# A change to a kernel

A Trainium2 kernel in raw Bass. Each change is traced through the code before it is run; then its result is given, and at the end why.

## The inputs

From the reference program:

~~~python
D_MODEL = 1024
BATCH = 1
SEQ = 1024
DEPTH = 1
DEC_BATCH = 1
DEC_SEQ = 1024
PAST_LEN = 128
N_META = 16
GRID_W = 64
Q_BLOCK = 128
ROPE_BASE = 10000.0
NORM_EPS = 1e-6
GQA_HEADS = D_MODEL // 128
GQA_KV_HEADS = GQA_HEADS // 4
GQA_HEAD_DIM = 64
MLA_HEADS = D_MODEL // 128
MLA_NOPE_DIM = 64
MLA_ROPE_DIM = 32
MLA_V_DIM = 64
MLA_Q_RANK = 3 * D_MODEL // 8
MLA_KV_RANK = D_MODEL // 4
N_EXPERTS = 16
CAPACITY_FACTOR = 2
EXPERT_FF = D_MODEL // 2
IN_SPLIT_SIZES = (
    GQA_HEADS * GQA_HEAD_DIM,
    GQA_KV_HEADS * GQA_HEAD_DIM,
    GQA_KV_HEADS * GQA_HEAD_DIM,
    MLA_Q_RANK,
    MLA_KV_RANK,
    MLA_ROPE_DIM,
    2 * D_MODEL,
)
IN_COLS = int(sum(IN_SPLIT_SIZES))
IN_SPLIT_IDX = tuple(int(i) for i in np.cumsum(IN_SPLIT_SIZES)[:-1])
kernel_name = 'hybrid_gqa_mla_ec_encoder'
_drawn_inputs = setup_inputs
def setup_inputs(seed: int = 0) -> dict:
    key = jax.random.key(seed)
    ks = jax.random.split(key, 24)
    f32 = jnp.float32
    def nrm(k, shape, scale):
        return jax.random.normal(k, shape, f32) * scale
    def gain(k, shape):
        return 1.0 + 0.05 * jax.random.normal(k, shape, f32)
    Dp = DEPTH
    return {
        'x_prompt': nrm(ks[0], (BATCH, SEQ, D_MODEL), 1.0),
        'x_sample': nrm(ks[1], (DEC_BATCH, DEC_SEQ, D_MODEL), 1.0),
        'meta_tokens': nrm(ks[2], (N_META, D_MODEL), 1.0),
        'attn_norm': gain(ks[3], (Dp, D_MODEL)),
        'w_in': nrm(ks[4], (Dp, D_MODEL, IN_COLS), D_MODEL ** -0.5),
        'gqa_q_norm': gain(ks[5], (Dp, GQA_HEAD_DIM)),
        'gqa_k_norm': gain(ks[6], (Dp, GQA_HEAD_DIM)),
        'mla_q_norm': gain(ks[7], (Dp, MLA_Q_RANK)),
        'mla_kv_norm': gain(ks[8], (Dp, MLA_KV_RANK)),
        'mla_w_uq': nrm(ks[9], (Dp, MLA_Q_RANK, MLA_HEADS * (MLA_NOPE_DIM + MLA_ROPE_DIM)), MLA_Q_RANK ** -0.5),
        'mla_w_ukv': nrm(ks[10], (Dp, MLA_KV_RANK, MLA_HEADS * (MLA_NOPE_DIM + MLA_V_DIM)), MLA_KV_RANK ** -0.5),
        'w_o_gqa': nrm(ks[11], (Dp, GQA_HEADS * GQA_HEAD_DIM, D_MODEL), (GQA_HEADS * GQA_HEAD_DIM) ** -0.5),
        'w_o_mla': nrm(ks[12], (Dp, MLA_HEADS * MLA_V_DIM, D_MODEL), (MLA_HEADS * MLA_V_DIM) ** -0.5),
        'w_out': nrm(ks[13], (Dp, D_MODEL, D_MODEL), D_MODEL ** -0.5),
        'ffn_norm': gain(ks[14], (Dp, D_MODEL)),
        'w_router': nrm(ks[15], (Dp, D_MODEL, N_EXPERTS), D_MODEL ** -0.5),
        'w_gate': nrm(ks[16], (Dp, N_EXPERTS, D_MODEL, EXPERT_FF), D_MODEL ** -0.5),
        'w_up': nrm(ks[17], (Dp, N_EXPERTS, D_MODEL, EXPERT_FF), D_MODEL ** -0.5),
        'w_down': nrm(ks[18], (Dp, N_EXPERTS, EXPERT_FF, D_MODEL), EXPERT_FF ** -0.5),
        'final_norm': gain(ks[19], (D_MODEL,)),
    }
def setup_inputs(seed=0):
    import zlib
    import numpy as np
    out = dict(_drawn_inputs(seed))
    spreads = {}
    factors = {'meta_tokens': 5.247,
     'attn_norm': 6.429,
     'gqa_q_norm': 8.0,
     'gqa_k_norm': 8.0,
     'mla_q_norm': 8.0,
     'mla_kv_norm': 6.921,
     'ffn_norm': 8.0}
    for name, (base, spread) in spreads.items():
        noise = np.random.default_rng([zlib.crc32(name.encode()), seed]).standard_normal(out[name].shape)
        drawn = base * np.exp(spread * noise) if base else spread * noise
        out[name] = __import__('jax').numpy.asarray(drawn.astype(out[name].dtype))
    for name, factor in factors.items():
        out[name] = (out[name] * factor).astype(out[name].dtype)
    return out
~~~

## The kernel

This version passes the check below. Parts that the changes do not touch are left out, as marked.

~~~python
import math
from contextlib import ExitStack
import concourse.bass as bass
from concourse import mybir
F32 = mybir.dt.float32
F32R = mybir.dt.float32r
I32 = mybir.dt.int32
U32 = mybir.dt.uint32
ALU = mybir.AluOpType
ACT = mybir.ActivationFunctionType
AX_X = mybir.AxisListType.X
AX_XY = mybir.AxisListType.XY
P = 128
D = 1024
DK = D // P
GROUPS = 2
SEQ = 1024
META = 16
TOK = SEQ + META
XCH = SEQ // P
STEPS = GROUPS * XCH + 1
DOUBLES = XCH // 2
EPS = 1e-6
HEADS = 8
KV = 2
# ... lines 26 to 29 left out
VD = 64
# ... lines 31 to 35 left out
TOKEN_COLS = KR0 + ROT
# ... lines 37 to 42 left out
HALF_CAP = CAP // 2
FK = FF // P
SLABS = FK + 2
SLAB = 2 * DK * P
RAW = 3
EARLY = 2 * (DK + 2 * (HEADS * HD // P)) * (TOK // 2)
QUADS = HEADS // KV
G_Q = QUADS * TOK
M_AT = 32
M_COPIES = 3
M_ROWS = 2 * M_AT + META
KEYS = SEQ + M_COPIES * M_AT
GQA_UNITS = GROUPS * KV
UNITS = [(0, g, kv) for g in range(GROUPS) for kv in range(KV)] + [(1, g, h) for h in range(HEADS) for g in range(GROUPS)]
RAW_UQ, RAW_UKV, LAT0 = 0, QRK * HEADS * QK_M, QRK * HEADS * QK_M + KVRK * D
def rows_of(s):
    return META if isinstance(s, int) and s == STEPS - 1 else P
class Chain:
    def __init__(self, eng, sem, per_step, s):
        self.eng, self.sem, self.per_step, self.s, self.n = eng, sem, per_step, s, 0
    def __call__(self, ins):
# ... lines 64 to 66 left out
    def end(self):
        assert self.n == self.per_step, (self.n, self.per_step)
def rsqrt(dve, link, v, mean, y, a):
    link(dve.tensor_scalar(v, mean, EPS, None, ALU.add))
    link(dve.tensor_scalar(y.bitcast(I32), v.bitcast(I32), 1, None, ALU.logical_shift_right))
    link(dve.tensor_scalar(y.bitcast(I32), y.bitcast(I32), -1.0, float(MAGIC), ALU.mult, ALU.add))
    for _ in range(NEWTON):
        link(dve.tensor_tensor(a, y, y, ALU.mult))
        link(dve.scalar_tensor_tensor(a, a, -0.5, v, ALU.mult, ALU.mult))
        link(dve.scalar_tensor_tensor(y, a, 1.5, y, ALU.add, ALU.mult))
# ... lines 77 to 101 left out
        o_t=t("o_t", [2, 2, GROUPS, HEADS * HD, TOK]),
# ... lines 103 to 108 left out
class Region:
    def __init__(self, nc, ctx, name, words):
        self.nc, self.base, self.words = nc, (nc.sbuf_base + 31) // 32 * 32, words
        ctx.enter_context(nc.sbuf_tensor(name, [P, words], F32))
    def at(self, word, name, shape, dt=F32):
        assert word + math.prod(shape[1:]) <= self.words
        return self.nc.alloc_sbuf_tensor_at(name, shape, dt, offset=self.base + 4 * word)
class Units:
    def __init__(self, nc, ctx, q0):
# ... lines 118 to 121 left out
        self.qk_loaded = [nc.alloc_semaphore("t_qk_loaded0"), nc.alloc_semaphore("t_qk_loaded1")]
        self.v_loaded = [nc.alloc_semaphore("t_v_loaded0"), nc.alloc_semaphore("t_v_loaded1")]
# ... lines 124 to 131 left out
    def load_qk(self, sp, scr, u):
# ... lines 133 to 135 left out
        if mla:
            half = slice(h % 2 * NOPE, h % 2 * NOPE + NOPE)
            turned = slice(h % 4 * ROT, h % 4 * ROT + ROT)
            for part in range(2):
                meta = k[0:QK_M, p, part, SEQ:KEYS].rearrange("p (c n) -> p c n", n=M_AT)[:, :, 0:META].bitcast(F32)
                for which, tile in enumerate((q[0:QK_M, part * TOK:(part + 1) * TOK], k[0:QK_M, p, part, :])):
                    sp.dma_start(tile[0:NOPE, 0:SEQ].bitcast(F32).rearrange("p (i n) -> p i n", n=2 * P),
                                 scr["mqk_x"][part, g, :, half, which, h // 2, :].rearrange("i p n -> p i n")).then_inc(loaded, 16)
# ... lines 144 to 167 left out
        for at in (0, M_AT):
# ... lines 169 to 172 left out
    def prepare(self, pool, ready):
        for p in range(2):
            pool.memset(self.v[:, p, XCH, :].bitcast(F32), 0.0).then_inc(ready, 1)
            pool.memset(self.v[:, p, 0:XCH, 2 * VD:2 * VD + 1].bitcast(F32), 1.0).then_inc(ready, 1)
# ... lines 177 to 179 left out
        for p in range(2):
# ... lines 181 to 184 left out
            for at in (0, M_AT):
                pool.wait_ge(ready, done)
                pool.memset(self.v[at:at + META, p, XCH, 2 * VD:2 * VD + 1].bitcast(F32), 1.0).then_inc(ready, 1)
                done += 1
    PREPARED = 16
class LatentLoads:
    def __init__(self, nc, early):
# ... lines 192 to 194 left out
        self.weights_loaded = nc.alloc_semaphore("l_weights_loaded")
        self.loaded = [nc.alloc_semaphore("l_loaded0"), nc.alloc_semaphore("l_loaded1")]
# ... lines 197 to 204 left out
class MixLoads:
    WIDE = TOK // 2
    NB = 2
    W = WIDE // NB
# ... lines 209 to 214 stand in the diff
        self.spare = q0.at(2 * self.HALF_K * P, "c_raw_out", [P, D])
        self.out_hi = early.at(0, "r_w_hi", [P, DK, D], F32R)
        self.out_lo = early.at(DK * D, "r_w_lo", [P, DK, D], F32R)
# ... lines 218 to 223 stand in the diff
        for part in range(2):
            if k == 0:
                tiles, src = slice(0, DK), scr["hn_t"][part, g, :, :, cols]
            else:
                tiles = slice(DK + (k - 1) * self.OK, DK + k * self.OK)
                src = scr["o_t"][k - 1, part, g, :, cols].rearrange("(k p) n -> p k n", p=P)
            sp.dma_start(tile[:, part, tiles, b * self.W:(b + 1) * self.W].bitcast(F32), src)\
                .then_inc(self.tokens_loaded[t % 2][b][k], 16)
    def load_piece(self, sp, io, m, mixer):
        sp.dma_start(self.raw[:, mixer, 0:DK, :],
                     io["w_in"][0, :, bass.ds(self.GATES + mixer * D + m * P, P)].rearrange("(k p) n -> p k n", p=P))\
            .then_inc(self.piece_loaded[mixer], 16)
        sp.dma_start(self.raw[:, mixer, DK:, :],
                     io["w_o_mla" if mixer else "w_o_gqa"][0, :, bass.ds(m * P, P)].rearrange("(k p) n -> p k n", p=P))\
            .then_inc(self.piece_loaded[mixer], 16)
class ResidualLoads:
    def __init__(self, nc, late):
        self.mt0 = late.at(0, "r_mt0", [P, 2, DK, P], F32R)
        self.loaded = [nc.alloc_semaphore("r_loaded0"), nc.alloc_semaphore("r_loaded1")]
# ... lines 243 to 277 left out
def steps(eng, body, before, after, left=0):
    first, last = (after + 3) // 2 * 2, (STEPS - 1 - before) // 2 * 2
# ... lines 280 to 282 left out
        for parity in range(2):
# ... lines 284 to 302 left out
def split_product(pe, out_of, k_tiles, hi_of, lo_of, w_hi, w_lo, spans, k_ready=None, between=None):
# ... lines 304 to 313 left out
def project(nc, io, scr, block, ident, early, ahead, passed):
    N = STEPS
    STAGED = 4
    sp_passed, pool_passed = passed
    with ExitStack() as ctx:
        def sb(name, shape, dt=F32):
            return ctx.enter_context(nc.sbuf_tensor("a_" + name, shape, dt))
        def sem(name):
            return nc.alloc_semaphore("a_" + name)
        at = 0
        raw, at = early.at(at, "a_raw", [P, STAGED, TOKEN_COLS]), at + STAGED * TOKEN_COLS
        proj, at = early.at(at, "a_proj", [P, 2, TOKEN_COLS]), at + 2 * TOKEN_COLS
        hn_hi, at = early.at(at, "a_hn_hi", [P, 2, DK, P], F32R), at + 2 * D
        hn_lo, at = early.at(at, "a_hn_lo", [P, 2, DK, P], F32R), at + 2 * D
        x, at = early.at(at, "a_x", [P, 2, D]), at + 2 * D
        turned, at = early.at(at, "a_turned", [P, HEADS + KV, 2, HD]), at + (HEADS + KV) * 2 * HD
        assert at <= EARLY and LAT0 + 2 * (QRK + KVRK) * P <= STAGED * TOKEN_COLS
        w_hi, w_lo = sb("w_hi", [P, DK, TOKEN_COLS], F32R), sb("w_lo", [P, DK, TOKEN_COLS], F32R)
# ... lines 332 to 346 left out
        acc = ctx.enter_context(nc.psum_tensor("a_acc", [P, 4, 512], F32))
# ... lines 348 to 351 left out
        piece_loaded = [sem(f"piece_loaded{k}") for k in range(STAGED)]
        piece_hi, piece_lo = sem("piece_hi"), sem("piece_lo")
# ... lines 354 to 362 left out
        STORES = 16 * 7
        CONSTS = 16 * 6
        rest = {}
# ... lines 366 to 371 left out
        def store_projected(eng, s, gg, g, cols, r):
            eng.dma_start(scr["gq_t"][gg, :, :, cols].rearrange("h p n -> p h n"),
                          q_st[:, :, 0:r].bitcast(F32)).then_inc(qkv_stored, 16)
            for part, tile in enumerate((kc_hi, kc_lo)):
                eng.dma_start(scr["gk_t"][part, gg, :, :, cols].rearrange("h p n -> p h n"),
                              tile[:, 0:KV, 0:r].bitcast(F32)).then_inc(qkv_stored, 16)
# ... lines 378 to 381 left out
        def _(sp):
# ... lines 383 to 403 left out
            def body(j, parity):
# ... lines 405 to 413 left out
                if valid(s):
                    groups, cols = place(s, g)
# ... lines 416 to 422 left out
                if valid(s):
                    groups, cols = place(s, g)
# ... lines 425 to 548 left out
        def _(dve):
# ... lines 550 to 569 left out
            def body(j, parity, parts=(0, 1, 2)):
# ... lines 571 to 575 left out
                if has_heads and 0 in parts:
# ... lines 577 to 588 left out
                    cols = slice(0, 13 if has_input else 12)
# ... lines 590 to 672 left out
    return dict(rest=rest, multiplied=(proj_filled, N), evacuated=[(proj_act, N), (proj_dve, N)], head_sums=(post_chain, (N - 1) * POST_LINKS + 1),
                used_table=(post_done, N - 1), turned=(tp_lo, fill("kcT", N - 1, 0)[0] + 1),
                stored=lambda steps_done: (qkv_stored, STORES * steps_done),
                inputs_stored=[(hn_stored[0], 32 * ((N + 1) // 2 + 1)), (hn_stored[1], 32 * (N // 2))])
def latents(nc, io, scr, block, ident, early, ahead, projected, first_units, pads_ready, passed):
    N = GROUPS * DOUBLES + 1
    PAIRS = HEADS // 2
    WIDE = 2 * P
    LATS = QRK + KVRK
    sp_passed, pool_passed = passed
    with ExitStack() as ctx:
        def sb(name, shape, dt=F32):
            return ctx.enter_context(nc.sbuf_tensor("l_" + name, shape, dt))
        def sem(name):
            return nc.alloc_semaphore("l_" + name)
# ... lines 688 to 697 left out
        lat_hi, lat_lo, raw = [None, None], [None, None], [ahead.lat0, None]
        lat_hi[0], lat_lo[0] = sb("lat_hi0", [P, LATS, WIDE], F32R), sb("lat_lo0", [P, LATS, WIDE], F32R)
        raw[1] = sb("lat1", [P, 2, LATS, P])
# ... lines 701 to 706 left out
        at = 0
        table, at = spare.at(at, "l_table", [P, XCH, 2 * ROT]), at + XCH * 2 * ROT
        meta_table, at = spare.at(at, "l_meta_table", [META, 2 * ROT]), at + 2 * ROT
        rot, at = spare.at(at, "l_rot", [P, 2, HEADS, ROT]), at + 2 * HEADS * ROT
        rot_a, at = spare.at(at, "l_rot_a", [P, 2, HEADS, ROT]), at + 2 * HEADS * ROT
        rot_b, at = spare.at(at, "l_rot_b", [P, 2, HEADS, ROT]), at + 2 * HEADS * ROT
        r_lo = [spare.at(at + p * 2 * WIDE, f"l_r_lo{p}", [P, 2, WIDE], F32R) for p in range(2)]
        acc = ctx.enter_context(nc.psum_tensor("l_acc", [P, 8, 512], F32))
# ... lines 715 to 717 left out
        piece_hi, piece_lo = sem("piece_hi"), sem("piece_lo")
# ... lines 719 to 724 left out
        stored, mv_stored = [sem("stored0"), sem("stored1")], [sem("mv_stored0"), sem("mv_stored1")]
        r_stored = [sem("r_stored0"), sem("r_stored1")]
        STORES = 16 * 4
# ... lines 728 to 822 left out
                    projected["rest"]["tensor"]()
# ... lines 824 to 973 left out
def grouped_attention(nc, io, scr, block, held, ident, queries_done, latents_done, latents_landed):
    PER = 3
    RING = 3
    WIDE = PER * P
# ... lines 978 to 983 left out
    BLOCKS = N // PER
# ... lines 985 to 1016 left out
    with ExitStack() as ctx:
        def sb(name, shape, dt=F32):
            return ctx.enter_context(nc.sbuf_tensor("t_" + name, shape, dt))
        def sem(name):
            return nc.alloc_semaphore("t_" + name)
# ... lines 1022 to 1037 left out
        stored = [sem("stored0"), sem("stored1")]
# ... lines 1039 to 1073 left out
        rest = {}
# ... lines 1075 to 1107 left out
        def _(pe):
# ... lines 1109 to 1188 left out
            PARTS = [[0, 1], [2, 3, 4], [5, 6, 7, XCH]]
# ... lines 1190 to 1277 left out
        def _(dve):
# ... lines 1279 to 1303 left out
            def lo(n):
                b, i, r = n // PER, n % PER, rows(n)
                for half in range(2):
# ... lines 1307 to 1312 left out
                    dve.tensor_tensor(pt_lo[span], tp[:, f % RING, :].rearrange("p (t n) -> p t n", t=4)[:, :, 0:r],
                                      pt_hi[span].bitcast(F32), ALU.subtract).then_inc(tp_lo, 1)
# ... lines 1315 to 1338 left out
        def _(pool):
# ... lines 1340 to 1351 left out
            def biases(n):
# ... lines 1353 to 1358 left out
                pool.tensor_scalar(bias[0:r, b % 2, i:i + 1], peak[0:r, b % 2, i:i + 1], meta_max[0:r, b % 2, i:i + 1], -1.0,
                                   ALU.max, ALU.mult).then_inc(bias_done, 1)
# ... lines 1361 to 1387 left out
            def split_hi(b):
                w = width(b)
                if b >= 2:
                    pool.wait_ge(stored[b % 2], stored_after[b - 2])
                pool.wait_ge(scaled, b + 1)
                pool.tensor_copy(out_hi[:, b % 2, 0:w], summed[:, b % 2, 0:w]).then_inc(out_hi_done, 1)
            def split_lo(b):
                w = width(b)
                pool.wait_ge(out_hi_done, b + 1)
                pool.tensor_tensor(out_lo[:, b % 2, 0:w], summed[:, b % 2, 0:w], out_hi[:, b % 2, 0:w].bitcast(F32),
                                   ALU.subtract).then_inc(out_done, 1)
# ... lines 1399 to 1417 left out
            def finish():
                for b in (BLOCKS - 2, BLOCKS - 1):
# ... lines 1420 to 1422 left out
            rest["gpsimd"] = finish
    return dict(rest=rest, scored=[(s_filled, N), (tp_filled, number["meta_scores", BLOCKS - 1] + 1)], exponentials=(exp_done, N),
                banks=[(tp_lo, x_until[-1]), (tp_act, number["scales", BLOCKS - 1] + 1)], multiplied=(o_filled, BLOCKS),
                summed=(o_summed, BLOCKS), split=(out_done, BLOCKS), stored=[(stored[p], store_total[p]) for p in range(2)])
def latent_attention(nc, io, scr, block, held, ident, grouped, pads_ready, mix_loads):
# ... lines 1428 to 1432 left out
    BLOCKS = 3
    N_UNITS = len(UNITS) - GQA_UNITS
    NB = BLOCKS * N_UNITS
# ... lines 1436 to 1442 stand in the diff
    SPREAD = TOK // 16
    ones_ready = (pads_ready, held.PREPARED + 2)
    def tile_of(t):
        return t // TILES, t % TILES
    def place_of(b):
        unit, third = b // BLOCKS, b % BLOCKS
        return unit % 2, third, slice(STARTS[third], STARTS[third] + WIDTHS[third]), WIDTHS[third]
    def chunk(b, c):
        _, third, cols, w = place_of(b)
        r = min(ROWS, w - c * ROWS)
        return cols.start + c * ROWS, r
    def groups_until(t):
        b, kk = tile_of(t)
        return GROUPS_OF * b + kk // 2
    def ring_slot(t):
        b, kk = tile_of(t)
        return (PAIRS * b + kk // 2) % RING, kk % 2
    def pair_before(t):
        b, kk = tile_of(t)
# ... lines 1462 to 1467 left out
        b, kk = tile_of(t)
        if kk in MAXIMA_AT:
# ... lines 1470 to 1473 left out
    with ExitStack() as ctx:
        def sb(name, shape, dt=F32):
            return ctx.enter_context(nc.sbuf_tensor("n_" + name, shape, dt))
        def sem(name):
            return nc.alloc_semaphore("n_" + name)
        q, k, v = held.q, held.k, held.v
        row_max = held.row_max
        sums = sb("sums", [VD + 1, 2, TOK])
        factor = sb("factor", [VD, TOK])
        o_hi, o_lo = sb("o_hi", [VD, TOK], F32R), sb("o_lo", [VD, TOK], F32R)
# ... lines 1484 to 1494 left out
        relayed, inverse_done = sem("relayed"), sem("inverse_done")
        out_chain, stored = sem("out_chain"), sem("stored")
        TOTAL, INVERSE, FACTOR, RELAYS = 16, 32, 48, 48
# ... lines 1498 to 1504 stand in the diff
                    if n == 0:
                        for done, value in grouped["scored"]:
                            sp.wait_ge(done, value)
                    else:
# ... lines 1509 to 1514 stand in the diff
                    held.load_v(sp, scr, u + 1)
# ... lines 1516 to 1527 stand in the diff
        @block.tensor
        def _(pe):
            def maxima(b, c):
                p, third, _, _ = place_of(b)
                at, r = chunk(b, c)
                if c == 0 and third == 0:
                    u = GQA_UNITS + b // BLOCKS
                    pe.wait_ge(held.qk_loaded[u % 2], held.qk_after[u])
                if b == 0 and c == 0:
                    pe.wait_ge(*grouped["exponentials"])
# ... lines 1538 to 1549 left out
            def scores(t):
                b, kk = tile_of(t)
                p, third, cols, w = place_of(b)
# ... lines 1553 to 1561 left out
                pe.matmul(out, k[0:QK_M + 1, p, 0, keys], q[p][0:QK_M + 1, cols], start=False, stop=True).then_inc(st_filled, 1)
            def values(t):
# ... lines 1564 to 1576 left out
                at, which = ring_slot(t)
# ... lines 1578 to 1583 left out
                grouped["rest"]["tensor"](part)
# ... lines 1585 to 1590 left out
            for t in range(NT + LAG):
# ... lines 1592 to 1598 left out
                if t == LAG:
                    pe.wait_ge(*grouped["summed"])
# ... lines 1601 to 1603 left out
        def _(act):
# ... lines 1605 to 1613 left out
            def hi(t):
# ... lines 1615 to 1618 left out
                if kk == XCH:
                    at_least(act, multiplied, TILES * (b - 1))
                    act.copy(p_meta[:, b % 2, 0:w], exps[0:M_ROWS, group % EXPS, 0, 0:w]).then_inc(hi_done, 1)
# ... lines 1622 to 1625 left out
                act.copy(p_hi[:, ring_slot(t)[0], :, 0:w], exps[:, group % EXPS, :, 0:w]).then_inc(hi_done, 1)
            def max_row(b):
                p, _, cols, w = place_of(b)
                act.wait_ge(row_filled, b + 1)
                act.copy(q[p][QK_M:QK_M + 1, cols], row_ps[0:1, 0:w]).then_inc(row_done, 1)
            def evacuate(b):
                p, third, cols, w = place_of(b)
                act.wait_ge(multiplied, TILES * (b + 1))
                if b == 0:
                    act.wait_ge(*grouped["split"])
# ... lines 1636 to 1641 stand in the diff
                b, kk = tile_of(t)
                exponential(t)
                if kk == 7 and b + 1 < NB:
                    max_row(b + 1)
                if kk >= 2 and kk % 2 == 0:
                    hi(t - 1)
                if kk == 0 and b >= 1:
# ... lines 1649 to 1655 stand in the diff
            dve.reciprocal(inverse[:, :], total[:, :]).then_inc(inverse_done, 1)
        @block.vector
        def _(dve):
            def peaks(b, c):
# ... lines 1660 to 1664 left out
            def lo(t):
# ... lines 1666 to 1669 left out
                if kk == XCH:
                    out = p_meta[M_AT:M_AT + META, b % 2, 0:w]
                    dve.tensor_tensor(out, exps[M_AT:M_AT + META, group % EXPS, 0, 0:w], out.bitcast(F32), ALU.subtract)\
                        .then_inc(lo_done, 1)
                    return
                at = ring_slot(t)[0]
                dve.tensor_tensor(p_lo[:, at, :, 0:w], exps[:, group % EXPS, :, 0:w], p_hi[:, at, :, 0:w].bitcast(F32),
                                  ALU.subtract).then_inc(lo_done, 1)
# ... lines 1678 to 1683 stand in the diff
            grouped["rest"]["vector"]()
            for t in range(NT):
                b, kk = tile_of(t)
                for ahead, c in chunks_at(t):
                    peaks(ahead, c)
                if kk >= 2 and kk % 2 == 0:
# ... lines 1690 to 1698 stand in the diff
                pool.wait_ge(done, value)
            for p in range(2):
                pool.memset(k[QK_M:QK_M + 1, p, 0, 0:TOK].bitcast(F32), -1.0).then_inc(ones_ready[0], 1)
                pool.wait_ge(ones_ready[0], held.PREPARED + 1 + p)
            grouped["rest"]["gpsimd"]()
            for landed, value in grouped["stored"]:
                pool.wait_ge(landed, value)
            for n in range(N_UNITS):
                _, g, h = UNITS[GQA_UNITS + n]
                p = n % 2
                pool.wait_ge(evacuated, BLOCKS * (n + 1))
                pool.dma_start(total[:, :], sums[VD:VD + 1, p, :].rearrange("o (a c) -> o a c", c=16)).then_inc(relayed, 16)
                pool.wait_ge(inverse_done, n + 1)
                pool.dma_start(scr["inverse_t"][n, :].rearrange("(a c) -> a c", c=16), inverse[:, :]).then_inc(relayed, 16)
# ... lines 1713 to 1724 stand in the diff
            pool.wait_ge(stored, 32 * N_UNITS)
    return dict(invert_last=invert_last, front_banks=[(max_done, 3 * NB), (row_done, NB)], back_banks=[(exp_done, NT), (evacuated, NB)],
                stored=(stored, 32 * N_UNITS))
def mix(nc, io, scr, block, loads, attended, w_out, residual_loads, passed):
    WIDE, NB, W, OK, HALF_K = loads.WIDE, loads.NB, loads.W, loads.OK, loads.HALF_K
    sp_passed = passed[0]
    with ExitStack() as ctx:
        def sb(name, shape, dt=F32):
            return ctx.enter_context(nc.sbuf_tensor("c_" + name, shape, dt))
        def sem(name):
# ... lines 1735 to 1748 stand in the diff
        stored = sem("stored")
        PASSES = GROUPS * 2
        def units(eng, body):
            body(0, 0, 0)
# ... lines 1753 to 1758 left out
        def _(sp):
            def load_pieces(t, m):
                for mixer in range(2):
                    n = 2 * (DK * t + m) + mixer
                    wait_alone(sp, piece_lo, n - 1, sp_passed)
                    loads.load_piece(sp, io, m, mixer)
            def load_out(k):
# ... lines 1766 to 1772 stand in the diff
                    wait_alone(sp, lo_done, NB * (n + 1), sp_passed)
                    for part, tile in enumerate((out_hi, out_lo)):
                        sp.dma_start(scr["mix_t"][part, t // 2, :, bass.ds(m, 1), (t % 2) * WIDE:(t % 2 + 1) * WIDE]
                                     .rearrange("p o n -> p (o n)"), tile[:, :].bitcast(F32)).then_inc(stored, 16)
                for m in range(DK if t == PASSES - 1 else 3):
                    if (t > 0 or m > 0) and m + 1 < DK:
                        load_pieces(t, m + 1)
# ... lines 1780 to 1786 stand in the diff
                        if m == DK - 1:
                            sp.wait_ge(piece_lo, 2 * DK * PASSES)
                            sp.wait_ge(stored, 32 * DK)
                            residual_loads.load_mixed(sp, scr, 0)
# ... lines 1791 to 1797 left out
            sp.wait_ge(stored, 32 * DK * PASSES)
        @block.tensor
        def _(pe):
            def body(t, m, parity):
                n = DK * t + m
                for b in range(NB):
                    pe.wait_ge(tokens_loaded[t % 2][b][0], 32 * (t // 2 + 1))
                    cols = slice(b * W, (b + 1) * W)
                    at_least(pe, prod_done, NB * n + b - 1)
                    if t == 0 and isinstance(m, int) and m == 0:
                        for done, value in attended["front_banks" if b == 0 else "back_banks"]:
                            pe.wait_ge(done, value)
                    for mixer in range(2):
                        if b == 0:
# ... lines 1812 to 1825 stand in the diff
            units(pe, body)
        @block.scalar
        def _(act):
            def split_pieces(t, m, parity):
# ... lines 1830 to 1836 stand in the diff
                at_least(act, prod_done, n)
                act.activation(gate[:, :, :], acc[:, b, 0:2, 0:W], ACT.Sigmoid).then_inc(gates_done, 1)
            def hi(t, m, b):
                n = NB * (DK * t + m) + b
# ... lines 1841 to 1847 stand in the diff
                        at_least(act, acc_filled, NB * (DK * t + m))
                        split_pieces(t, m + 1, 1 - parity)
                    elif t + 1 < PASSES:
                        act.wait_ge(acc_filled, NB * (DK * t + m))
                        split_pieces(t + 1, 0, 0)
                    for b in range(NB):
                        gates(t, m, b)
                        hi(t, m, b)
                    if t == PASSES - 1:
                        act.wait_ge(out_loaded, 16 * (m + 1))
                        act.copy(w_out[0][:, m, :], loads.spare[:, :]).then_inc(out_split_hi, 1)
# ... lines 1859 to 1869 left out
                    body(DK - 1, 1, True)
        @block.vector
        def _(dve):
            def split_pieces(t, m, parity):
# ... lines 1874 to 1881 stand in the diff
                dve.tensor_tensor(prod[:, :, :], gate[:, :, :], acc[:, b, 2:4, 0:W], ALU.mult).then_inc(prod_done, 1)
                dve.wait_ge(prod_done, n + 1)
                at_least(dve, hi_done, n)
                dve.tensor_tensor(mixed[:, :], prod[:, 0, :], prod[:, 1, :], ALU.add).then_inc(sum_done, 1)
# ... lines 1886 to 1892 stand in the diff
                    if not last:
                        split_pieces(t, m + 1, 1 - parity)
                    elif t + 1 < PASSES:
                        split_pieces(t + 1, 0, 0)
                    for b in range(NB):
                        combine(t, m, b)
                    if t == PASSES - 1:
                        dve.wait_ge(out_split_hi, m + 1)
                        dve.tensor_tensor(w_out[1][:, m, :], loads.spare[:, :], w_out[0][:, m, :].bitcast(F32),
                                          ALU.subtract).then_inc(out_split_lo, 1)
# ... lines 1903 to 1916 left out
def residual(nc, io, scr, block, ident, w_out, loads, mixed_done, passed):
# ... lines 1918 to 1920 left out
    with ExitStack() as ctx:
        def sb(name, shape, dt=F32):
            return ctx.enter_context(nc.sbuf_tensor("r_" + name, shape, dt))
        def sem(name):
            return nc.alloc_semaphore("r_" + name)
        w_hi, w_lo = w_out
# ... lines 1927 to 1938 left out
        acc = ctx.enter_context(nc.psum_tensor("r_acc", [P, 2, D], F32))
        tp = ctx.enter_context(nc.psum_tensor("r_tp", [P, DK, P], F32))
        lg = ctx.enter_context(nc.psum_tensor("r_lg", [P, 512], F32))
        at = ctx.enter_context(nc.psum_tensor("r_at", [E, 512], F32))
        gain_loaded, router_loaded = sem("gain_loaded"), sem("router_loaded")
        pe_passed = sem("pe_passed")
        loaded, x_loaded = loads.loaded, [sem("x_loaded0"), sem("x_loaded1")]
# ... lines 1946 to 1949 left out
        stored, aff_stored = [sem("stored0"), sem("stored1")], [sem("aff_stored0"), sem("aff_stored1")]
# ... lines 1951 to 1958 left out
        def _(sp):
            def load(s, g):
# ... lines 1961 to 1967 left out
                else:
                    cols = bass.ds(tile_index(s, g) * P, P)
# ... lines 1970 to 1979 left out
            def body(j, parity):
# ... lines 1981 to 1984 left out
                if valid(s):
                    r = rows(s)
                    wait_alone(sp, h_done, s + 1, sp_passed)
                    sp.dma_start(scr["h_rows"][row_range(s, g), :], h[0:r, g, :]).then_inc(stored[g], 16)
                    wait_alone(sp, t_done, s + 1, sp_passed)
                    sp.dma_start(scr["t_rows"][row_range(s, g), :], t_tile[0:r, g, :]).then_inc(stored[g], 16)
# ... lines 1991 to 2001 left out
            sp.wait_ge(stored[0], 32 * ((N + 1) // 2))
            sp.wait_ge(stored[1], 32 * (N // 2))
# ... lines 2004 to 2108 left out
def choose(nc, io, scr, rows_t, gates_t, out_rows, w_raw, w_hi, w_lo):
    LISTS = GROUPS * E
    ROUNDS = (CAP + 7) // 8
    HALF = TOK // 2
    with ExitStack() as ctx:
        def sb(name, shape, dt=F32):
            return ctx.enter_context(nc.sbuf_tensor("s_" + name, shape, dt))
        def sem(name):
            return nc.alloc_semaphore("s_" + name)
        aff = sb("aff", [2 * LISTS, HALF])
        top, index = sb("top", [2 * LISTS, ROUNDS * 8]), sb("index", [2 * LISTS, ROUNDS * 8], U32)
# ... lines 2120 to 2122 left out
        front, back = sb("front", [HALF_CAP, 4, LISTS]), sb("back", [HALF_CAP, 4, LISTS])
# ... lines 2124 to 2204 left out
def experts(nc, io, scr, outs, rows_t, gates_t, out_rows, weights, raw, w_hi, w_lo):
    NT = 2 * GROUPS
    W = NT * HALF_CAP
    LATE_SLABS = {1: 3, 5: 4, 7: 5}
    with ExitStack() as ctx:
        def sb(name, shape, dt=F32):
            return ctx.enter_context(nc.sbuf_tensor("e_" + name, shape, dt))
        def sem(name):
            return nc.alloc_semaphore("e_" + name)
# ... lines 2214 to 2657 left out
def row_map():
# ... lines 2659 to 2663 left out
    back = np.stack([x_offset + TOK // 2, 0 * x_offset], axis=1)
    return np.concatenate([front, back]).astype(np.float32)
def build(nc, io, outs):
    scr = scratch_tensors(nc)
    with nc.cleanup_on_exit(), ExitStack() as ctx:
        block = ctx.enter_context(nc.Block())
        ident = ctx.enter_context(nc.sbuf_tensor("ident", [P, P], F32))
# ... lines 2671 to 2675 left out
        mix_loads, residual_loads = MixLoads(nc, early, late), ResidualLoads(nc, late)
        w_out = (mix_loads.out_hi, mix_loads.out_lo)
        with ExitStack() as held_ctx:
            held, pads_ready = Units(nc, held_ctx, late), nc.alloc_semaphore("t_pads_ready")
            queries_done, done, landed = latents(nc, io, scr, block, ident, early, ahead, projected, held, pads_ready, passed)
            grouped = grouped_attention(nc, io, scr, block, held, ident, queries_done, done, landed)
            attended = latent_attention(nc, io, scr, block, held, ident, grouped, pads_ready, mix_loads)
        mixed_done = mix(nc, io, scr, block, mix_loads, attended, w_out, residual_loads, passed)
        residual(nc, io, scr, block, ident, w_out, residual_loads, mixed_done, passed)
    with ExitStack() as ctx:
# ... lines 2686 to 2690 left out
        w_hi = weights.at(RAW * SLAB, "w_hi", [P, SLABS, SLAB], F32R)
        w_lo = weights.at((RAW + SLABS) * SLAB, "w_lo", [P, SLABS, SLAB], F32R)
        choose(nc, io, scr, rows_t, gates_t, out_rows, w_raw, w_hi, w_lo)
        experts(nc, io, scr, outs, rows_t, gates_t, out_rows, weights, w_raw, w_hi, w_lo)
def kernel(**inputs):
# ... lines 2696 to 2703 left out
    for name, a in arrays.items():
        io[name] = nc.dram_tensor("in_" + name, a.shape, mybir.dt.from_np(a.dtype), kind="ExternalInput").ap()
# ... lines 2706 to 2709 left out
~~~

## The check

Each version is built for the chip and then run in the instruction-level simulator with its race detector on. The run must end, and the outputs must be finite and agree with the reference within bounds. A version can fail by a data race, a semaphore race, a deadlock, NaN or inf, wrong values, a read of memory that it has not written, or a refusal by the build. The simulator fills memory that was never written with NaN and refuses most reads of bytes that still belong to an earlier tile.

## Change 1, to the kernel above

~~~diff
--- before.py
+++ after.py
@@ -209,6 +209,9 @@
     OK = HEADS * HD // P
     HALF_K = DK + OK
     GATES = TOKEN_COLS
+    SPLIT_AT = 195520
+    SPLIT_BYTES = 4 * 4 * HALF_K * P
+    THIRDS = [slice(0, HALF_K // 3), slice(HALF_K // 3, 2 * HALF_K // 3), slice(2 * HALF_K // 3, HALF_K)]
     def __init__(self, nc, early, q0):
         self.first = early.at(0, "c_tokens0", [P, 2, DK + 2 * self.OK, self.WIDE], F32R)
         self.raw = q0.at(0, "c_raw", [P, 2, self.HALF_K, P])
@@ -218,6 +221,9 @@
         self.tokens_loaded = [[[nc.alloc_semaphore(f"c_tokens_loaded{p}{b}{k}") for k in range(3)] for b in range(self.NB)]
                               for p in range(2)]
         self.piece_loaded = [nc.alloc_semaphore("c_piece_loaded0"), nc.alloc_semaphore("c_piece_loaded1")]
+        self.split = nc.alloc_sbuf_tensor_at("c_w_front", [P, 2, 2, self.HALF_K, P], F32R, offset=self.SPLIT_AT)
+        self.piece_hi, self.piece_lo = nc.alloc_semaphore("c_piece_hi"), nc.alloc_semaphore("c_piece_lo")
+        self.third_hi = nc.alloc_semaphore("c_third_hi")
     def load_tokens(self, sp, scr, tile, t, b, k):
         g, h = t // 2, t % 2
         cols = slice(h * self.WIDE + b * self.W, h * self.WIDE + (b + 1) * self.W)
@@ -1436,7 +1442,9 @@
     NT = TILES * NB
     WIDE = WIDTHS[0]
     LAG = 5
+    PIECE_THIRDS = [1, 3, 7]
     PAIRS = XCH // 2
+    PARTS = [slice(at, at + TOK // 10) for at in range(0, TOK, TOK // 10)]
     GROUPS_OF = PAIRS + 1
     RING, EXPS = 3, 3
     MAXIMA_AT = {7: (2, 0), 1: (1, 1), 3: (1, 2)}
@@ -1498,7 +1506,6 @@
         SCALED, HIGH, LOW, LINKS = 1, 2, 3, 3
         @block.sync
         def _(sp):
-            grouped["rest"]["sync"]()
             for n in range(N_UNITS):
                 u = GQA_UNITS + n
                 if u + 1 < len(UNITS):
@@ -1509,6 +1516,7 @@
                         sp.wait_ge(st_filled, TILES * BLOCKS * n)
                     held.load_qk(sp, scr, u + 1)
                     if n == 0:
+                        grouped["rest"]["sync"]()
                         sp.wait_ge(*grouped["multiplied"])
                     else:
                         sp.wait_ge(multiplied, TILES * BLOCKS * n)
@@ -1516,12 +1524,11 @@
                 if n == 1:
                     for landed, value in grouped["stored"]:
                         sp.wait_ge(landed, value)
-                if n in (N_UNITS - 5, N_UNITS - 4, N_UNITS - 3, N_UNITS - 2):
-                    at = n - (N_UNITS - 5)
-                    mix_loads.load_tokens(sp, scr, mix_loads.first, 0, at // 2, at % 2)
-            sp.wait_ge(stored, 32 * (N_UNITS - 1))
-            for nb in range(mix_loads.NB):
-                mix_loads.load_tokens(sp, scr, mix_loads.first, 0, nb, 2)
+                at = n - (N_UNITS - 7)
+                if 0 <= at < 3 * mix_loads.NB:
+                    if at == 2 * mix_loads.NB:
+                        sp.wait_ge(stored, 32 * N_UNITS // GROUPS)
+                    mix_loads.load_tokens(sp, scr, mix_loads.first, 0, at % mix_loads.NB, at // mix_loads.NB)
             sp.wait_ge(st_filled, TILES * BLOCKS * (N_UNITS - 1))
             for mixer in range(2):
                 mix_loads.load_piece(sp, io, 0, mixer)
@@ -1636,6 +1643,12 @@
                 if third == 0 and b // BLOCKS >= 2:
                     act.wait_ge(out_chain, LINKS * (b // BLOCKS - 2) + LOW)
                 act.copy(sums[:, p, cols], o_ps[0:VD + 1, b % 2, 0:w]).then_inc(evacuated, 1)
+            def piece_high(j):
+                which = mix_loads.THIRDS[j]
+                if j == 0:
+                    act.wait_ge(mix_loads.piece_loaded[0], 32)
+                act.copy(mix_loads.split[:, 0, 0, which, :], mix_loads.raw[:, 0, which, :])\
+                    .then_inc(mix_loads.piece_hi if j == 2 else mix_loads.third_hi, 1)
             grouped["rest"]["scalar"]()
             max_row(0)
             for t in range(NT):
@@ -1649,7 +1662,11 @@
                     hi(t - 1)
                 if kk == LAG and b >= 1:
                     evacuate(b - 1)
+                if b == NB - 1 and kk in PIECE_THIRDS:
+                    piece_high(PIECE_THIRDS.index(kk))
             hi(NT - 1)
+            act.wait_ge(mix_loads.piece_loaded[1], 32)
+            act.copy(mix_loads.split[:, 0, 1, :, :], mix_loads.raw[:, 1, :, :]).then_inc(mix_loads.piece_hi, 1)
             evacuate(NB - 1)
         def invert_last(dve):
             dve.wait_ge(relayed, RELAYS * (N_UNITS - 1) + TOTAL)
@@ -1678,6 +1695,16 @@
             def invert(n):
                 dve.wait_ge(relayed, RELAYS * n + TOTAL)
                 dve.reciprocal(inverse[:, :], total[:, :]).then_inc(inverse_done, 1)
+            def piece_low(j):
+                which = mix_loads.THIRDS[j]
+                if j == 2:
+                    dve.wait_ge(mix_loads.piece_hi, 1)
+                else:
+                    dve.wait_ge(mix_loads.third_hi, j + 1)
+                ins = dve.tensor_tensor(mix_loads.split[:, 1, 0, which, :], mix_loads.raw[:, 0, which, :],
+                                        mix_loads.split[:, 0, 0, which, :].bitcast(F32), ALU.subtract)
+                if j == 2:
+                    ins.then_inc(mix_loads.piece_lo, 1)
             for c in range(3):
                 peaks(0, c)
             peaks(1, 0)
@@ -1690,9 +1717,15 @@
                     lo(t - 1)
                 if kk == 0 and b >= 1:
                     lo(t - 1)
-                if b % BLOCKS == 0 and kk == 7 and b >= BLOCKS:
+                if b % BLOCKS == 1 and kk == 0 and b >= BLOCKS:
                     invert(b // BLOCKS - 1)
+                if b == NB - 1 and kk in (3, 5):
+                    piece_low(kk // 2 - 1)
             lo(NT - 1)
+            piece_low(2)
+            dve.wait_ge(mix_loads.piece_hi, 2)
+            dve.tensor_tensor(mix_loads.split[:, 1, 1, :, :], mix_loads.raw[:, 1, :, :],
+                              mix_loads.split[:, 0, 1, :, :].bitcast(F32), ALU.subtract).then_inc(mix_loads.piece_lo, 1)
         @block.gpsimd
         def _(pool):
             for done, value in grouped["scored"]:
@@ -1713,12 +1746,18 @@
                 pool.wait_ge(relayed, RELAYS * n + INVERSE)
                 pool.dma_start(factor[:, :], spread(scr["inverse_t"][n, :], 0, VD)).then_inc(relayed, 16)
                 pool.wait_ge(relayed, RELAYS * n + FACTOR)
-                pool.tensor_tensor(sums[0:VD, p, :], sums[0:VD, p, :], factor[:, :], ALU.mult).then_inc(out_chain, 1)
+                for cols in PARTS:
+                    ins = pool.tensor_tensor(sums[0:VD, p, cols], sums[0:VD, p, cols], factor[:, cols], ALU.mult)
+                ins.then_inc(out_chain, 1)
                 pool.wait_ge(out_chain, LINKS * n + SCALED)
                 at_least(pool, stored, 32 * n)
-                pool.tensor_copy(o_hi[:, :], sums[0:VD, p, :]).then_inc(out_chain, 1)
+                for cols in PARTS:
+                    ins = pool.tensor_copy(o_hi[:, cols], sums[0:VD, p, cols])
+                ins.then_inc(out_chain, 1)
                 pool.wait_ge(out_chain, LINKS * n + HIGH)
-                pool.tensor_tensor(o_lo[:, :], sums[0:VD, p, :], o_hi[:, :].bitcast(F32), ALU.subtract).then_inc(out_chain, 1)
+                for cols in PARTS:
+                    ins = pool.tensor_tensor(o_lo[:, cols], sums[0:VD, p, cols], o_hi[:, cols].bitcast(F32), ALU.subtract)
+                ins.then_inc(out_chain, 1)
                 pool.wait_ge(out_chain, LINKS * n + LOW)
                 for part, tile in enumerate((o_hi, o_lo)):
                     pool.dma_start(scr["o_t"][1, part, g, h * VD:(h + 1) * VD, :], tile[:, :].bitcast(F32)).then_inc(stored, 16)
@@ -1735,14 +1774,17 @@
             return nc.alloc_semaphore("c_" + name)
         tokens = [loads.first, sb("tokens1", [P, 2, DK + 2 * OK, WIDE], F32R)]
         raw = loads.raw
-        w_hi, w_lo = sb("w_hi", [P, 2, 2, HALF_K, P], F32R), sb("w_lo", [P, 2, 2, HALF_K, P], F32R)
+        back = sb("w_back", [P, 2, 2, HALF_K, P], F32R)
+        w_hi, w_lo = [loads.split[:, 0], back[:, 0]], [loads.split[:, 1], back[:, 1]]
         gate = sb("gate", [P, 2, W])
         prod = sb("prod", [P, 2, W])
+        assert nc.sbuf_base <= loads.SPLIT_AT
+        sb("split_kept", [P, (loads.SPLIT_AT + loads.SPLIT_BYTES - nc.sbuf_base) // 4])
         mixed = sb("mixed", [P, W])
         out_hi, out_lo = sb("out_hi", [P, WIDE], F32R), sb("out_lo", [P, WIDE], F32R)
         acc = ctx.enter_context(nc.psum_tensor("c_acc", [P, 2, 4, 512], F32))
         tokens_loaded, piece_loaded = loads.tokens_loaded, loads.piece_loaded
-        piece_hi, piece_lo = sem("piece_hi"), sem("piece_lo")
+        piece_hi, piece_lo = loads.piece_hi, loads.piece_lo
         out_loaded, out_split_hi, out_split_lo = sem("out_loaded"), sem("out_split_hi"), sem("out_split_lo")
         acc_filled, gates_done, prod_done, sum_done, hi_done, lo_done = (
             sem("acc_filled"), sem("gates_done"), sem("prod_done"), sem("sum_done"), sem("hi_done"), sem("lo_done"))
@@ -1766,7 +1808,6 @@
                 at_least(sp, out_split_lo, k)
                 sp.dma_start(loads.spare[:, :], io["w_out"][0, k * P:(k + 1) * P, :]).then_inc(out_loaded, 16)
             load_pieces(0, 1)
-            sp.wait_ge(*attended["stored"])
             for t in range(PASSES):
                 def store(m):
                     n = DK * t + m
@@ -1780,7 +1821,9 @@
                     if t + 1 < PASSES:
                         if t > 0 and m == 0:
                             sp.wait_ge(acc_filled, NB * DK * t)
-                        for part_of in range(m * NB, (m + 1) * NB):
+                        if t == 0 and m == 1:
+                            sp.wait_ge(*attended["stored"])
+                        for part_of in (range(0), range(4), range(4, 6))[m] if t == 0 else range(m * NB, (m + 1) * NB):
                             loads.load_tokens(sp, scr, tokens[(t + 1) % 2], t + 1, part_of // 3, part_of % 3)
                     else:
                         load_out(m)
@@ -1812,14 +1855,14 @@
                             pe.wait_ge(piece_lo, 2 * n + 1 + mixer)
                         for k in range(DK):
                             for at, (w, part) in enumerate(((w_hi, 0), (w_hi, 1), (w_lo, 0))):
-                                pe.matmul(acc[:, b, mixer, 0:W], w[:, parity, mixer, k, :],
+                                pe.matmul(acc[:, b, mixer, 0:W], w[parity][:, mixer, k, :],
                                           tokens[t % 2][:, part, k, cols],
                                           start=(k == 0 and at == 0), stop=(k == DK - 1 and at == 2))
                     for mixer in range(2):
                         pe.wait_ge(tokens_loaded[t % 2][b][1 + mixer], 32 * (t // 2 + 1))
                         for k in range(OK):
                             for at, (w, part) in enumerate(((w_hi, 0), (w_hi, 1), (w_lo, 0))):
-                                ins = pe.matmul(acc[:, b, 2 + mixer, 0:W], w[:, parity, mixer, DK + k, :],
+                                ins = pe.matmul(acc[:, b, 2 + mixer, 0:W], w[parity][:, mixer, DK + k, :],
                                                 tokens[t % 2][:, part, DK + mixer * OK + k, cols],
                                                 start=(k == 0 and at == 0), stop=(k == OK - 1 and at == 2))
                     ins.then_inc(acc_filled, 1)
@@ -1830,7 +1873,7 @@
                 for mixer in range(2):
                     n = 2 * (DK * t + m) + mixer
                     act.wait_ge(piece_loaded[mixer], 32 * (DK * t + m + 1))
-                    act.copy(w_hi[:, parity, mixer, :, :], raw[:, mixer, :, :]).then_inc(piece_hi, 1)
+                    act.copy(w_hi[parity][:, mixer, :, :], raw[:, mixer, :, :]).then_inc(piece_hi, 1)
             def gates(t, m, b):
                 n = NB * (DK * t + m) + b
                 act.wait_ge(acc_filled, n + 1)
@@ -1841,7 +1884,6 @@
                 act.wait_ge(sum_done, n + 1)
                 at_least(act, stored, 32 * (DK * t + m))
                 act.copy(out_hi[:, b * W:(b + 1) * W], mixed[:, :]).then_inc(hi_done, 1)
-            split_pieces(0, 0, 0)
             for t in range(PASSES):
                 def body(m, parity, last):
                     if not last:
@@ -1874,8 +1916,8 @@
                 for mixer in range(2):
                     n = 2 * (DK * t + m) + mixer
                     dve.wait_ge(piece_hi, n + 1)
-                    dve.tensor_tensor(w_lo[:, parity, mixer, :, :], raw[:, mixer, :, :],
-                                      w_hi[:, parity, mixer, :, :].bitcast(F32), ALU.subtract).then_inc(piece_lo, 1)
+                    dve.tensor_tensor(w_lo[parity][:, mixer, :, :], raw[:, mixer, :, :],
+                                      w_hi[parity][:, mixer, :, :].bitcast(F32), ALU.subtract).then_inc(piece_lo, 1)
             def combine(t, m, b):
                 n = NB * (DK * t + m) + b
                 dve.wait_ge(gates_done, n + 1)
@@ -1886,7 +1928,6 @@
                 dve.wait_ge(hi_done, n + 1)
                 dve.tensor_tensor(out_lo[:, b * W:(b + 1) * W], mixed[:, :], out_hi[:, b * W:(b + 1) * W].bitcast(F32),
                                   ALU.subtract).then_inc(lo_done, 1)
-            split_pieces(0, 0, 0)
             attended["invert_last"](dve)
             for t in range(PASSES):
                 def body(m, parity, last):
~~~

### Trace

1. Hunks in order.
- `MixLoads` constants: `SPLIT_AT`, `SPLIT_BYTES`, `THIRDS`.
- `MixLoads.__init__`: fixed-address tensor `c_w_front`, semaphores `piece_hi`, `piece_lo`, `third_hi`.
- Latent attention constants `PIECE_THIRDS`, `PARTS`.
- SP: `grouped["rest"]["sync"]()` moves behind the first `load_qk`.
- SP: token loads are rescheduled and the `stored` wait changes.
- ACT: `piece_high` and a whole-mixer copy for mixer 1. DVE: `piece_low` and a later `invert`.
- Pool: three operations are cut into ten column parts.
- Mix: `w_hi`/`w_lo` become lists over `loads.split` and `back`; `split_kept` is added; the wait on `attended["stored"]` moves to t=0, m=1; the `range` of loads changes; both `split_pieces(0, 0, 0)` calls go.

2. Space. HD is 64 and HEADS 8, so OK = 4 and HALF_K = 12. `SPLIT_BYTES` = 4*4*12*128 = 24576, equal to [2, 2, 12, 128] in 4-byte words. The tensor covers 195520 to 220096. After `split_kept` come `mixed` (1040 bytes) and `out_hi`, `out_lo` (2080 each), ending at 225312 with the 32-byte starts. Against 229376 of active bytes that leaves 4064. The 16 KiB descriptor scratch must then lie below the stack base; the printed lines do not show where, and no refusal follows from them. The old layout held `w_hi` and `w_lo` at 49152 bytes together, and `back` plus `split` also hold 49152, so growth is at most the gap before `SPLIT_AT`, which `split_kept` absorbs.

3. Is `c_w_front` free while attention runs? Of the `n_` tensors only sums, factor, `o_hi` and `o_lo` are printed; the declarations of `exps`, `p_hi`, `p_lo` are left out. Overlap with them cannot be formed and stays open. For the earlier `t_` tensors, SP waits for `grouped["stored"]` at n=1, long before it issues the pieces, and ACT waits for `piece_loaded`. That orders the stored grouped outputs ahead of the writes.

4. Does the moved `grouped["rest"]["sync"]()` close a cycle? SP now first waits for `grouped["scored"]`. Pool already waits for the same values before its own `grouped["rest"]["gpsimd"]()`, so scoring does not need Pool's remainder. Whether it needs SP's remaining stores lies in left-out lines; no cycle is visible.

5. Piece split on ACT and DVE. NB = 3*16 = 48. At b=47, kk=1, ACT waits `piece_loaded[0]` >= 32, and `load_piece` raises it by 16 twice. SP issues those loads after `st_filled` >= TILES*3*15, reached when unit 14 is scored, before b=45. ACT copies slices 0:4, 4:8, 8:12; `third_hi` becomes 1, 2, then `piece_hi` 1. DVE at kk=3 runs `piece_low(0)` (3//2-1 = 0) and at kk=5 `piece_low(1)`, waiting `third_hi` 1 and 2. After the loop `piece_low(2)` waits `piece_hi` 1 and raises `piece_lo` to 1; mixer 1 brings each to 2. In mix, n = 2*(DK*t+m)+mixer first meets n=2, expecting `piece_hi` 3. The counts agree with the two removed calls.

6. Does only the last DVE third increment matter? The first two thirds carry none, but the VectorE queue is strict FIFO, so the third's increment follows theirs. For operands, all are SBUF, with elementwise subtract and copy, legal on these engines.

7. Pool parts. TOK//10 = 104, so `range(0, 1040, 104)` gives ten full slices. The last part increments. Each Q7 core handles its own 16 partitions in order, and each part touches the same partitions, so completion of the last instruction on all cores covers the earlier ones. `LINKS` = 3 per unit is kept.

8. Token loads at the front. at = n - 9. n=9,10 load k=0; n=11,12 load k=1; n=13,14 load k=2, for b=0,1. k=1 reads `o_t[0]`, guarded by the grouped stores awaited at n=1.

9. k=2 reads `scr["o_t"][1, part, 0, :, cols]`, every head row of group 0, because t=0 gives g=0. The guard at n=13 is `sp.wait_ge(stored, 32 * N_UNITS // GROUPS)` = 32*16//2 = 256, which is eight units. Which eight? `UNITS` ends with `for h in range(HEADS) for g in range(GROUPS)`: g is the inner loop. Unit n is h = n//2, g = n%2. Units 0..7 are heads 0..3 of both groups. Group 0 occupies units 0, 2, ..., 14. The count would suffice only if all of group 0 came first.

10. Does another wait cover units 8, 10, 12, 14? At n=13 SP waits `multiplied` >= TILES*3*13, saying that the PE finished units 0..12. Evacuating unit 12 waits for `out_chain` LOW of unit 10, which precedes unit 10's DMA to `o_t`. Pool's `at_least(pool, stored, 32 * n)` ties unit 10 to the stores of units up to 9, so unit 8 is covered indirectly. Nothing covers the stores of unit 12. Unit 14 has only just had its `load_qk` issued by SP in the same trip; its output cannot exist yet.

11. The removed lines waited `stored` >= 32*(N_UNITS-1) = 480, units 0..14, exactly the last group-0 unit. No such wait now stands before the k=2 loads. At n=14 no `stored` wait runs at all. The later `attended["stored"]` wait comes after both reads were issued. Pool in turn never waits on `tokens_loaded` before storing unit 14. The SP DMA read and the Pool DMA writes of the same DRAM rows are therefore unordered, and the Trainium skill states that only the completion semaphore orders a DMA reading what another DMA writes.

12. Mix, remaining. `(range(0), range(4), range(4, 6))[m]` gives six loads at t=0, m=0..2, as before. t=1's loads follow `attended["stored"]` (512). `back`'s high half is written by ACT after `evacuate(NB - 1)`, by when the PE has finished all values, and its low half by DVE behind ACT's `piece_hi`.

13. Ranking. The certain fault is the k=2 load at n=13 and 14, guarded by 256 where 480 is needed. It conflicts with the stores of units 12 and 14 and takes stale or never-written rows for head 7. The race detector should meet the unordered access pair on `o_t` before mix consumes the rows. A never-written read (G) or NaN later (E) is the alternative label. Forecast: a data race in DRAM.

Verdict before the run: it fails with a data race (chance of passing: 4 in 100).

### Result

The version produced NaN or inf.

~~~text
NonfiniteError: o_t has 33280 nan elements, 25%
~~~

## Trying a fix

Steps 9 to 11 found it. `W` is 260, so one k=2 load reads 128*4*260 = 133120 elements. The 33280 NaN are one 128-row tile, 25%: likely heads 6 and 7, units 12 and 14. The repair needs `stored` >= 480 before both k=2 loads; issuing them after the pieces keeps that wait from delaying the pieces.

~~~diff
--- before.py
+++ after.py
@@ -1526,11 +1526,12 @@
                         sp.wait_ge(landed, value)
                 at = n - (N_UNITS - 7)
-                if 0 <= at < 3 * mix_loads.NB:
-                    if at == 2 * mix_loads.NB:
-                        sp.wait_ge(stored, 32 * N_UNITS // GROUPS)
+                if 0 <= at < 2 * mix_loads.NB:
                     mix_loads.load_tokens(sp, scr, mix_loads.first, 0, at % mix_loads.NB, at // mix_loads.NB)
             sp.wait_ge(st_filled, TILES * BLOCKS * (N_UNITS - 1))
             for mixer in range(2):
                 mix_loads.load_piece(sp, io, 0, mixer)
+            sp.wait_ge(stored, 32 * (N_UNITS - 1))
+            for nb in range(mix_loads.NB):
+                mix_loads.load_tokens(sp, scr, mix_loads.first, 0, nb, 2)
         @block.tensor
         def _(pe):
~~~

The value 480 covers units 0 to 14, so all group 0 rows have landed before either k=2 read. Every load still raises its own semaphore by the same count. The piece loads precede the new wait, so ACT at block 47 cannot be held by it, and unit 14 needs only `evacuate(44)` and `invert(14)` at block 46. The remaining risk is a hidden overlap of `c_w_front` or the moved mix tensors with tensors declared in left-out lines. Chance of passing: 79 in 100.

The patched version passed the check.

The run shows that waiting for 480 before both k=2 loads is enough; that each of them needs it follows from the code, since no run held back only one. The patched version was not run on a chip. The patch cures the fault, but gives up the k=2 loads at n=13 and 14. With g outermost in `UNITS`, 256 would cover group 0; neither the try nor its run tested that. "needs only `evacuate(44)` and `invert(14)`" is false: unit 14's output also needs `evacuate(42)`, `evacuate(43)` and unit 13's stores. Heads 6 and 7 stay likely.

## Why change 1 failed

The rule that decides this comes from the code: a `stored` count names the first units in `UNITS` order, so a threshold has to cover the last unit whose rows the load reads. Before the change, SP waited for `32 * (N_UNITS - 1)`, which covers unit 14.

A chip would be harmed (not run): the load would take old HBM bytes, since the DMA skill page orders a dependent DMA only by the completion semaphore.

The trace in hindsight. Steps 9 to 11 reached the cause. Step 13 went wrong: "The race detector should meet the unordered access pair on `o_t` before mix consumes the rows."

It assumed that the pair is reported first and that NaN appears only later. Step 10 had already said of unit 14 that "its output cannot exist yet". The DMA read at n=13 is issued before unit 14 can produce anything, so it meets NaN-filled scratch before the conflicting Pool store. The check's own statement, that memory never written is filled with NaN, pointed to a failure at that read.

Step 13 also speaks of "stale or never-written rows for head 7" alone. Two heads' worth were missing, likely heads 6 and 7, so unit 10 had likely landed in this run. The patched version passed, so no second fault showed.

To carry over. When a semaphore threshold stands for a count of finished units, list which units that count covers in the order of the unit table. If the producer of the data cannot have run by then, forecast what the read itself meets in the NaN-filled scratch before forecasting a race.
